# A change to a kernel

A Trainium2 kernel in raw Bass. Each change is traced through the code before it is run; then its result is given, and at the end why.

## The inputs

From the reference program:

~~~python
D_MODEL = 1024
BATCH = 1
SEQ = 128
DEPTH = 1
DEC_BATCH = 1
DEC_SEQ = 1024
PAST_LEN = 128
GRID_W = 64
N_DIR = 2
N_DN_HEADS = 8
DN_HEAD_DIM = 128
D_DN = N_DN_HEADS * DN_HEAD_DIM
D_RG = 1024
N_RG_BLOCKS = 8
RG_BLOCK = D_RG // N_RG_BLOCKS
D_MIX = D_DN + D_RG
CONV_W = 4
CONV_PAD_L = 2
CONV_PAD_R = CONV_W - 1 - CONV_PAD_L
CHUNK = 64
RG_C = 8.0
EPS = 1e-6
OFF_Z = 3 * D_DN
OFF_B = 4 * D_DN
OFF_A = OFF_B + N_DIR * N_DN_HEADS
OFF_RX = OFF_A + N_DIR * N_DN_HEADS
OFF_RG = OFF_RX + D_RG
D_IN = OFF_RG + D_RG
kernel_name = 'hybrid_deltanet_rglru_diffusion_step'
_drawn_inputs = setup_inputs
def setup_inputs(seed: int = 0) -> dict:
    key = jax.random.key(seed)
    ks = jax.random.split(key, 23)
    f32 = jnp.float32
    nrm = lambda k, shape, s: s * jax.random.normal(k, shape, f32)
    L = DEPTH
    dt = jnp.exp(jax.random.uniform(ks[14], (L, N_DIR, N_DN_HEADS), f32, math.log(1e-3), math.log(1e-1)))
    u = jax.random.uniform(ks[22], (L, N_DIR, D_RG), f32, 0.9, 0.999)
    log_sig = jnp.log(u) / RG_C
    return {
        'x_prompt': nrm(ks[0], (BATCH, SEQ, D_MODEL), 1.0),
        'x_sample': nrm(ks[1], (DEC_BATCH, DEC_SEQ, D_MODEL), 1.0),
        'state_delta': nrm(ks[2], (DEC_BATCH, L, N_DIR, N_DN_HEADS, DN_HEAD_DIM, DN_HEAD_DIM), 0.3),
        'state_rglru': nrm(ks[3], (DEC_BATCH, L, N_DIR, D_RG), 0.5),
        'c': nrm(ks[4], (DEC_BATCH, D_MODEL), 1.0),
        'c_ctx': nrm(ks[5], (D_MODEL,), 1.0),
        'ada_w': nrm(ks[6], (L, D_MODEL, 3 * D_MODEL), D_MODEL ** -0.5),
        'ada_b': nrm(ks[7], (L, 3 * D_MODEL), 0.02),
        'pre_norm_w': 1.0 + nrm(ks[8], (L, D_MODEL), 0.02),
        'post_norm_w': 1.0 + nrm(ks[9], (L, D_MODEL), 0.02),
        'w_in': nrm(ks[10], (L, D_MODEL, D_IN), D_MODEL ** -0.5),
        'w_out': nrm(ks[11], (L, D_MIX, D_MODEL), D_MIX ** -0.5),
        'dn_conv_w': nrm(ks[12], (L, CONV_W, 3 * D_DN), CONV_W ** -0.5),
        'dn_a_log': jnp.log(jax.random.uniform(ks[13], (L, N_DIR, N_DN_HEADS), f32, 1.0, 16.0)),
        'dn_dt_bias': dt + jnp.log(-jnp.expm1(-dt)),
        'dn_norm_w': 1.0 + nrm(ks[15], (L, DN_HEAD_DIM), 0.02),
        'rg_conv_w': nrm(ks[16], (L, CONV_W, D_RG), CONV_W ** -0.5),
        'rg_conv_b': nrm(ks[17], (L, D_RG), 0.01),
        'rg_w_r': nrm(ks[18], (L, N_DIR, N_RG_BLOCKS, RG_BLOCK, RG_BLOCK), RG_BLOCK ** -0.5),
        'rg_b_r': nrm(ks[19], (L, N_DIR, D_RG), 0.01),
        'rg_w_i': nrm(ks[20], (L, N_DIR, N_RG_BLOCKS, RG_BLOCK, RG_BLOCK), RG_BLOCK ** -0.5),
        'rg_b_i': nrm(ks[21], (L, N_DIR, D_RG), 0.01),
        'rg_lam': log_sig - jnp.log(-jnp.expm1(log_sig)),
    }
def setup_inputs(seed=0):
    import zlib
    import numpy as np
    out = dict(_drawn_inputs(seed))
    spreads = {}
    factors = {'state_delta': 4.599,
     'state_rglru': 5.957,
     'post_norm_w': 15.892,
     'dn_norm_w': 27.297,
     'rg_conv_b': 3.656,
     'rg_b_r': 44.057,
     'rg_b_i': 8.0}
    for name, (base, spread) in spreads.items():
        noise = np.random.default_rng([zlib.crc32(name.encode()), seed]).standard_normal(out[name].shape)
        drawn = base * np.exp(spread * noise) if base else spread * noise
        out[name] = __import__('jax').numpy.asarray(drawn.astype(out[name].dtype))
    for name, factor in factors.items():
        out[name] = (out[name] * factor).astype(out[name].dtype)
    return out
~~~

## The kernel

This version passes the check below. Parts that the changes do not touch are left out, as marked.

~~~python
import math
from contextlib import ExitStack
import numpy as np
import concourse.bass as bass
from concourse import mybir
ALU = mybir.AluOpType
ACT = mybir.ActivationFunctionType
AX = mybir.AxisListType
F32 = mybir.dt.float32
F32R = mybir.dt.float32r
P = 128
D = 1024
KT = D // P
HEADS = 8
NCH = 9
TOK = NCH * P
GAP = 2
TW = TOK + GAP
RAW = 2 + TW + 1
GROUPS = [(0, 386), (386, 384), (770, 384)]
DIRS = 2
INST = DIRS * NCH
# ... lines 23 to 25 left out
EPS = 1e-6
MASKED = -1e30
BLK = 32
SQ = BLK * BLK
# ... lines 30 to 33 left out
def col(c):
    return 0 if c == 0 else GAP + P * c
class Count:
    def __init__(self, sem, before, per_head):
        self.sem, self.before, self.per_head = sem, before, per_head
    def at(self, head, n):
        return head * self.per_head + (self.before + n)
    def prev(self, head, n):
        return self.at(head, n - self.per_head)
    def next(self, head, n):
        return self.at(head, n + self.per_head)
class Chain:
    def __init__(self, engine, sem):
        self.engine, self.sem, self.n = engine, sem, 0
# ... lines 48 to 59 left out
def hybrid_layer(nc, x_prompt, x_sample, state_delta, state_rglru, c, c_ctx, ada_w, ada_b, pre_norm_w,
# ... lines 61 to 64 left out
    with ctx:
        def sem(name):
            return ctx.enter_context(nc.semaphore(name))
        sizes = {
            "hT": KT * TW, "w": 2 * KT * P, "w_hi": 2 * KT * P, "hT_hi": KT * TW,
            "raw": 2 * RAW, "kq": 2 * TW, "vT": TW, "xf": TW, "decay": 2 * TOK,
            "nmat": 2 * TOK, "ktok": TOK, "vtok": TOK, "sub": 3 * SQ, "sub_tmp": 256, "Z": INST * P,
# ... lines 72 to 78 stand in the diff
        FIRST = sizes["hT"] + sizes["w"] + sizes["w_hi"]
        with ExitStack() as plain:
            hT, w_raw, w_hi = (plain.enter_context(nc.sbuf_tensor(n, [P, sizes[of]], kind))
# ... lines 82 to 92 left out
        at, off = {}, 0
# ... lines 94 to 96 left out
        def view(name, start=0, n=None):
            n = sizes[name] - start if n is None else n
            return arena[:, at[name] - FIRST + start:at[name] - FIRST + start + n]
# ... lines 100 to 103 left out
        raw = view("raw").rearrange("p (j t) -> p j t", j=2)
        kq = view("kq").rearrange("p (j t) -> p j t", j=2)
        kT, qT = kq[:, 0], kq[:, 1]
        vT = view("vT")
        xf = view("xf")
        decay = view("decay").rearrange("p (m i) -> p m i", i=P)
        nmat = view("nmat").rearrange("p (m i) -> p m i", i=P)
        ktok = view("ktok").rearrange("p (c d) -> p c d", d=P)
        vtok = view("vtok").rearrange("p (c d) -> p c d", d=P)
        sub = [view("sub", i * SQ, SQ) for i in range(3)]
        block_in, block_T = (s.rearrange("p (m c) -> p m c", c=BLK) for s in (sub[0], sub[2]))
        Z = view("Z").rearrange("p (m i) -> p m i", i=P)
        Zt = view("Zt").rearrange("p (m i) -> p m i", i=P)
        Qb = view("sub", SQ, 2 * 3 * 64).rearrange("p (b m i) -> p b m i", b=2, i=64)
        def pair_cols(t, m, odd):
            return t[:, m].rearrange("p (b t c) -> p b t c", t=2, c=BLK)[:, :, odd]
        sz, sg = view("sz"), view("sg")
        RA, RB, RC, RH = (view("rg", i * TW, TW) for i in range(4))
        rhs_v, vt, vd, S_new = (view("sub", 2 * SQ + 2 * P * i, 2 * P).rearrange("p (d v) -> p d v", d=2) for i in range(4))
# ... lines 123 to 128 stand in the diff
            spare += n
            return arena[:, spare - FIRST - n:spare - FIRST]
        tri = before_heads(2 * P).rearrange("p (d i) -> p d i", d=2)
        mask32 = view("mask32", 0, 4).rearrange("p (d b) -> p d b", d=2)
        mask64 = view("mask32", 4, 2)
        colsA, colsB = view("colsA"), view("colsB")
        ones = before_heads(P)
        ba = before_heads(NCH * 32).rearrange("p (c n) -> p c n", n=32)
        cols = {n: view(n).rearrange("p (c n) -> p c n", n=16) for n in ("cum", "beta", "eG", "edec", "gl")}
        cols["tot"] = before_heads(NCH * 16).rearrange("p (c n) -> p c n", n=16)
        o_tok = RA[:, 0:TOK].rearrange("p (c d) -> p c d", d=P)
        hc = view("head_cols")
        small = before_heads(88)
# ... lines 142 to 148 stand in the diff
        hcc = {n: hc[:, 100 + i * 10:100 + i * 10 + NCH]
               for i, n in enumerate(("ssk", "ssq", "rk2", "rkinv", "sso", "rstd", "epsq"))}
        st_rg = hc[:, 244:260].rearrange("p (d b) -> p d b", b=8)
# ... lines 152 to 169 left out
        square_out = view("rg", 3 * TW, D)
# ... lines 171 to 178 left out
        banks = [ctx.enter_context(nc.psum_tensor(f"bank{i}", [P, 512], F32)) for i in range(8)]
        scr_G = nc.dram_tensor("scr_G", (DIRS, HEADS, TOK), F32, kind="Internal").ap()
        scr_o = nc.dram_tensor("scr_o", (2 * HEADS, P, TOK), F32, kind="Internal").ap()
# ... lines 182 to 200 left out
        w_hi_made = Count(sem("w_hi_made"), 9, 6)
        w_lo_made = Count(sem("w_lo_made"), 9, 6)
        projected = Count(sem("projected"), 24, 18)
# ... lines 204 to 211 stand in the diff
        S_in = Count(sem("S_in"), 0, 2)
        wg_in = Count(sem("wg_in"), 0, 4)
        head_cols_made = Count(sem("head_cols_made"), 0, 4)
        masked = Count(sem("masked"), 0, 2)
        decay_exped = Count(sem("decay_exped"), 0, INST)
# ... lines 217 to 288 left out
        def _(sp):
            sp.dma_start(rowsA[0:96, :], dn_conv_w[0].rearrange("j (t p) -> (j t) p", p=P)).then_inc(rows_in, 16)
            sp.dma_start(rowsA[96:128, :], rg_conv_w[0].rearrange("j (t p) -> (j t) p", p=P)).then_inc(rows_in, 16)
            for first, src in ((B_C, c_ctx.rearrange("(k p) -> k p", p=P)), (B_C + 8, c[0].rearrange("(k p) -> k p", p=P)),
# ... lines 293 to 299 left out
                sp.dma_start(rowsB[first:first + src.shape[0], :], src).then_inc(rows_in, 16)
# ... lines 301 to 323 left out
            def load_w(slot, src):
                sp.dma_start(w_raw[:, slot], src).then_inc(w_loaded[slot].sem, 16)
# ... lines 326 to 337 left out
            def load_rows(head):
                for d in range(DIRS):
                    sp.dma_start(g_rows[:, d], scr_G[d, bd(head, 1), :].to_broadcast([P, TOK])).then_inc(decay_in.sem, 16)
# ... lines 341 to 344 left out
            def load_gates(head):
                for n, src in enumerate((rg_w_r[0, 0], rg_w_r[0, 1], rg_w_i[0, 0], rg_w_i[0, 1])):
                    sp.dma_start(wg[:, n], src[bd(head, 1)].rearrange("a k j -> (a k) j")).then_inc(wg_in.sem, 16)
# ... lines 348 to 362 left out
            def loads_a(b):
                load_tile(4, b)
                load_tile(5, b)
                sp.wait_ge(unblocked.sem, unblocked.next(b, 2))
# ... lines 367 to 426 left out
        def _(gp):
            own = Chain(gp, g_own)
            own(gp.memset(ident, 0.0))
            own(gp.affine_select(out=ident, in_=ident, compare_op=ALU.not_equal, fill=1.0, base=0,
                                 pattern=[[-1, P]], channel_multiplier=1))
            own(gp.memset(tri, 1.0))
            own(gp.affine_select(out=tri[:, 0], in_=tri[:, 0], compare_op=ALU.is_ge, fill=0.0, base=0,
                                 pattern=[[1, P]], channel_multiplier=-1))
# ... lines 435 to 440 stand in the diff
                    r = 2 * b + 1 - d
                    own(gp.memset(mask32[BLK * r:BLK * r + BLK, d, b:b + 1], 1.0))
            own(gp.memset(mask64[64:P, 0:1], 1.0))
# ... lines 444 to 448 left out
            own(gp.memset(sub[0], 0.0))
# ... lines 450 to 456 left out
            runs = [(0, 0, P), (P, P + GAP, TOK - P)]
            def head_col(n, to, head):
                gp.tensor_copy(hcv[to], chv[n][:, bd(head, 1)].rearrange("p a d c -> p (a d) c")).then_inc(head_cols_made.sem, 1)
            def masks(b):
                gp.wait_ge(decay_in.sem, decay_in.next(b, 2) * 16)
# ... lines 462 to 466 left out
            def phase_a(b):
# ... lines 468 to 470 left out
                gp.wait_ge(decay_exped.sem, decay_exped.next(b, INST))
# ... lines 472 to 505 left out
            def residual(buf, n):
                gp.wait_ge(xr_in[buf], n)
                for half, add in enumerate((pos_row_res[:, buf], pos_col_res)):
                    cc = slice(512 * half, 512 * half + 512)
                    gp.tensor_tensor(x_res[:, buf, cc], x_res[:, buf, cc], add, ALU.add).then_inc(xr_added, 1)
# ... lines 511 to 514 left out
        def _(pe):
            pe.wait_ge(consts_made, 1)
            pe.wait_ge(rows_in, 16 * 11)
            pe.transpose(banks[6][:, 0:P], rowsA, ident).then_inc(cols_turned, 1)
            pe.transpose(banks[7][:, 0:B_ROWS], rowsB[0:B_ROWS, :], ident[0:B_ROWS, 0:B_ROWS]).then_inc(cols_turned, 1)
            pe.wait_ge(silu_c_made, 1)
            for n in range(NCH):
                pe.wait_ge(x_normed, n + 1)
                for half in range(2):
                    if n:
                        pe.wait_ge((h_made_v, h_made_a)[half], 4 * n)
                    for k in range(4):
                        mm = pe.transpose(banks[6 + half][:, P * k:P * k + P],
                                          x_in[:, n % 2, P * (4 * half + k):P * (4 * half + k) + P], ident)
                    mm.then_inc(x_turned, 1)
                if n < KT:
                    pe.wait_ge(ada_in[n], 16)
                    for j in range(6):
                        mm = pe.matmul(banks[j][0:2, :], silu_c[:, :, n], adaw[:, n, 512 * j:512 * j + 512],
                                       start=(n == 0), stop=(n == KT - 1))
                        if n == KT - 1:
                            mm.then_inc(ada_done, 1)
            pe.wait_ge(h_made_v, 4 * NCH)
            for m in range(16):
                pe.wait_ge(mod_row_made, m // 4 + 1)
                mm = pe.transpose(banks[6][:, 2 * m:2 * m + 2], mod_row[0:2, P * m:P * m + P], ident[0:2, 0:2])
            mm.then_inc(mod_turned, 1)
# ... lines 542 to 547 left out
            for g, (o, n) in enumerate(GROUPS):
                pe.wait_ge(h_lo_made, KT * (2 + g) + 1)
                for k in range(KT):
                    mm = split_product(banks[5 + g][:, 0:n], k == 0, k == KT - 1, 1, k, slice(o, o + n))
                if g == 2:
                    mm.then_inc(ba_done, 1)
            def project_first(tile):
                pe.wait_ge(w_lo_made.sem, tile + 2)
                for g, (o, w) in enumerate(GROUPS):
# ... lines 557 to 559 left out
                    for k in range(KT):
                        mm = split_product(banks[n % 2][:, 0:w], k == 0, k == KT - 1, tile % 2, k, slice(o, o + w))
                    mm.then_inc(projected.sem, 1)
            def project(first, count, b):
                for u in range(first, first + count):
# ... lines 565 to 568 left out
                    if k == 0:
                        if n < 2:
                            pe.wait_ge(gate_tanh.sem, gate_tanh.at(b, 11 + n))
                        elif n >= 16:
                            pe.wait_ge(gate_tanh.sem, gate_tanh.next(b, n - 14))
# ... lines 574 to 576 left out
                    mm = split_product(proj_bank(n)[:, 0:w], k == 0, k == KT - 1, j % 2, k, slice(o, o + w))
                    if k == KT - 1:
                        mm.then_inc(projected.sem, 1)
            project_first(0)
            pe.wait_ge(baT_made, 3)
            for ch in range(NCH):
                mm = pe.transpose(banks[2][:, 32 * ch:32 * ch + 32], baT[0:32, col(ch):col(ch) + P], ident[0:32, 0:32])
            mm.then_inc(ba_turned, 1)
# ... lines 585 to 593 left out
            for d in range(DIRS):
                if d == 1:
                    pe.wait_ge(G_taken, 2)
                for ch in range(NCH):
                    mm = pe.matmul(banks[row_banks[d][ch // 4]][0:8, P * (ch % 4):P * (ch % 4) + P],
                                   g[:, ch, 8 * d:8 * d + 8], tri[:, d], start=True, stop=True)
                    if ch % 4 == 3 or ch == NCH - 1:
# ... lines 601 to 612 stand in the diff
                    for i in range(3):
                        mm = pe.transpose(banks[5 + n][:, P * i:P * i + P], o_tok[:, 3 * n + i], ident)
                    mm.then_inc(o_turned.sem, 1)
            def gate(i, b):
# ... lines 617 to 619 left out
                else:
                    pe.wait_ge(gate_tanh.sem, gate_tanh.next(b, i - 1))
                pe.matmul(banks[i % 2][:, 0:n], wg[:, 2 * of_input + d], xf[:, o:o + n], start=True, stop=True)\
                  .then_inc(gated.sem, 1)
            def phase_a(b, first=False):
                pe.wait_ge(silued.sem, silued.at(b, 3))
                if first:
                    pe.wait_ge(G_taken, 8)
# ... lines 628 to 641 stand in the diff
                                       kT[:, col(ch):col(ch) + P], kq[:, :, col(ch):col(ch) + P], start=True, stop=True)
                    mm.then_inc(scored.sem, 1)
                    if f == 2:
                        project(51, 5, b)
# ... lines 646 to 658 stand in the diff
                for i in range(3):
# ... lines 660 to 666 stand in the diff
                    if g >= 2:
                        pe.wait_ge(Q_taken.sem, Q_taken.at(b, 6 * level + g - 1))
                    elif level:
# ... lines 670 to 675 left out
                    for i in range(3):
                        m = 3 * g + i
                        cols_in = Zt[:, m, 64 * d:64 * d + 64] if level else pair_cols(Zt, m, d)
                        mm = pe.matmul(bank[:, 64 * i:64 * i + 64], nmat[:, m], cols_in, start=True, stop=True)
                    mm.then_inc(Q_done.sem, 1)
                def join32(g):
                    bank, d = 3 if g % 2 == 0 else 6, 0 if g < 3 else 1
# ... lines 683 to 687 left out
                    for i in range(3):
                        pe.matmul(banks[bank][:, 64 * i:64 * i + 64], Z[:, 3 * g + i], Qb[:, g % 2, i], start=True, stop=True)
                    for i in range(3):
                        mm = pe.matmul(banks[bank + 1][0:64, 64 * i:64 * i + 64], Qb[:, g % 2, i],
                                       pair_cols(Z, 3 * g + i, 1 - d), start=True, stop=True)
                    mm.then_inc(dZ_done.sem, 1)
                def join64(g):
                    bank = banks[3 if g % 2 == 0 else 6]
# ... lines 696 to 698 left out
                    r, to = (hi, lo) if g < 3 else (lo, hi)
                    for i in range(3):
                        mm = pe.matmul(bank[to, 64 * i:64 * i + 64], Qb[:, g % 2, i], Z[:, 3 * g + i, r], start=True, stop=True)
                    mm.then_inc(dZ_done.sem, 1)
# ... lines 703 to 772 left out
            pe.transpose(banks[7][0:16, 0:P], hc[:, 244:260], ident).then_inc(states_turned, 1)
            def out_tile(buf, n, first=False):
# ... lines 775 to 778 left out
                for half in range(2):
                    for k in range(16):
# ... lines 781 to 784 left out
                        for i, (a, b) in enumerate(((ot_hi, wo_hi), (ot_hi, wo_lo), (ot_lo, wo_hi))):
                            mm = pe.matmul(banks[2 * buf + half][:, :], a[:, buf, kk], b[:, k, cc],
                                           start=(k == 0 and i == 0), stop=(k == 15 and i == 2))
                mm.then_inc(y_done, 1)
# ... lines 789 to 795 left out
        def _(act):
# ... lines 797 to 799 left out
            def x_tile(buf, n):
# ... lines 801 to 805 left out
                act.activation(square_out, x_in[:, buf], ACT.Square, accum_out=x_ss[:, buf:buf + 1]).then_inc(x_squared, 1)
# ... lines 807 to 809 left out
                first = 0 if isinstance(n, int) and n == 0 else GAP + P * n
                for k in range(4):
                    act.activation(hT[:, 4 + k, bd(first, P)], banks[7][:, P * k:P * k + P], ACT.Copy).then_inc(h_made_a, 1)
# ... lines 813 to 821 left out
            def high_w(slot, loaded):
                act.wait_ge(w_loaded[slot].sem, loaded)
                act.activation(w_hi[:, slot], w_raw[:, slot], ACT.Copy).then_inc(w_hi_made.sem, 1)
            act.wait_ge(consts_made, 1)
            act.activation(hT_hi[:, :, P:P + GAP], hT[:, :, P:P + GAP], ACT.Copy).then_inc(h_hi_made, 1)
            for n, (s, o, w) in enumerate(SEGMENTS):
# ... lines 828 to 832 left out
                for k in range(KT):
# ... lines 834 to 837 left out
                    act.activation(hT_hi[:, k, o:o + w], hT[:, k, o:o + w], ACT.Copy).then_inc(h_hi_made, 1)
# ... lines 839 to 841 left out
            def take_first(n):
                o, w = GROUPS[n % 3]
                act.wait_ge(projected.sem, n + 1)
                act.activation(raw[:, n // 3 % 2, 2 + o:2 + o + w], banks[n % 2][:, 0:w], ACT.Copy).then_inc(proj_taken.sem, 1)
            def take_projection(n, b):
# ... lines 847 to 849 left out
                if j < 4:
                    if g == 0:
                        act.wait_ge(conv_done.sem, conv_done.at(b, j + 1))
                    act.activation(raw[:, j % 2, 2 + o:2 + o + w], proj_bank(n)[:, 0:w], ACT.Copy).then_inc(proj_taken.sem, 1)
                else:
# ... lines 855 to 858 left out
                    act.activation((sz, sg)[j - 4][:, o:o + w], proj_bank(n)[:, 0:w], ACT.Copy).then_inc(proj_taken.sem, 1)
# ... lines 860 to 881 left out
            for to, src in ((kT, RA), (qT, RB)):
                act.activation(to, src, ACT.Silu, scale=2.0).then_inc(silued.sem, 1)
            for n in range(9, 12):
# ... lines 885 to 890 stand in the diff
                                   accum_out=hcc["sso"][:, ch:ch + 1]).then_inc(o_squared.sem, 1)
            def take_gate(i, b):
                d, of_input, (o, n) = i // 6, i % 6 // 3, GROUPS[i % 3]
                to, bias = (RC, bi_h) if of_input else (RA, br_h)
                act.wait_ge(gated.sem, gated.at(b, i + 1))
                act.activation(to[:, o:o + n], banks[i % 2][:, 0:n], ACT.Tanh, scale=0.5, bias=bias[:, d:d + 1])\
# ... lines 897 to 902 left out
            def decay_squared(d, b):
                act.wait_ge(rg_t_made.sem, rg_t_made.at(b, 3 * d + 2))
                act.activation(RC, RA, ACT.Square).then_inc(rg_t_made.sem, 1)
# ... lines 906 to 908 left out
            def phase_a(b, first=False):
                for n in range(3):
                    act.wait_ge(turned.sem, turned.next(b, n + 1))
# ... lines 912 to 921 stand in the diff
                take_projection(6, b)
                act.wait_ge(head_cols_made.sem, head_cols_made.next(b, 1))
                if not first:
                    act.wait_ge(stepped.sem, stepped.at(b, 18))
                for d in range(DIRS):
                    act.wait_ge(masked.sem, masked.next(b, d + 1))
                    for ch in range(NCH):
                        m = NCH * d + ch
                        act.activation(decay[:, m], Zt[:, m], ACT.Exp, bias=hcv["ncum"][:, d, ch:ch + 1])\
# ... lines 931 to 933 left out
                act.wait_ge(ss_done.sem, ss_done.next(b, 1))
                act.activation(hcc["rkinv"], hcc["ssk"], ACT.Sqrt).then_inc(rk_root.sem, 1)
                if not first:
                    act.wait_ge(o_meaned.sem, o_meaned.at(b, 1))
                    act.activation(hcc["rstd"], hcc["rstd"], ACT.Sqrt).then_inc(o_rooted.sem, 1)
# ... lines 939 to 942 left out
                act.wait_ge(rk_root.sem, rk_root.next(b, 1))
                for n in range(3):
                    act.wait_ge(turned.sem, turned.next(b, 3 + n + 1))
                    for i in range(3):
                        c1 = 3 * n + i
                        act.activation(vtok[:, c1], banks[2 + n][:, P * i:P * i + P], ACT.Copy,
                                       scale=hcc["rkinv"][:, c1:c1 + 1]).then_inc(turn_taken.sem, 1)
                take_projection(11, b)
                high_w(1, w_loaded[1].at(b, 3) * 16)
                for n in (12, 13):
# ... lines 953 to 966 stand in the diff
                    act.wait_ge(oz_stored.sem, oz_stored.at(b, 1) * 16)
                for i in range(3):
                    first_gate(i, b)
                first_decay(b)
                take_projection(16, b)
                act.wait_ge(Zt_cleared.sem, Zt_cleared.next(b, 1))
                for d in range(DIRS):
                    src = block_T if d else block_in
                    act.wait_ge(unblocked.sem, unblocked.next(b, d + 1))
                    if d:
                        take_projection(17, b)
                    for q in range(4):
                        r = slice(BLK * q, BLK * q + BLK)
                        act.activation(Zt[r, NCH * d:NCH * d + NCH, r], src[r, NCH * d:NCH * d + NCH, :], ACT.Copy)\
                           .then_inc(Zt_placed.sem, 1)
            def joins(b, last=False):
                def take_joined(level, g):
                    act.wait_ge(dZ_done.sem, dZ_done.at(b, 6 * level + g + 1))
                    m = slice(3 * g, 3 * g + 3)
                    if level:
                        ps = banks[3 + 3 * (g % 2)][:, 0:3 * 64].rearrange("p (m i) -> p m i", i=64)
                        r, cc = (slice(0, 64), slice(64, P)) if g < 3 else (slice(64, P), slice(0, 64))
                        act.activation(Z[r, m, cc], ps[r], ACT.Copy).then_inc(dZ_taken.sem, 1)
                        return
                    for to, bank, below in ((Zt, 3, g < 3), (Z, 4, g >= 3)):
                        ps = banks[bank + 3 * (g % 2)][:, 0:3 * 64].rearrange("p (m i) -> p m i", i=64)
                        for n in (0, 1):
                            r, cc = (2 * n + 1, 2 * n) if below else (2 * n, 2 * n + 1)
                            r, cc, bc = (slice(BLK * i, BLK * i + BLK) for i in (r, cc, n))
                            act.activation(to[r, m, cc], ps[r if to is Zt else bc, :, bc], ACT.Copy).then_inc(dZ_taken.sem, 1)
# ... lines 997 to 1026 left out
            def scan(b, last=False):
                done = [0, 0]
                for step in range(NCH):
                    chunk = (step, step if step == 0 else NCH - step)
                    for to, scale in ((vd, "Pdec"), (vt, "Pk")):
                        if to is vd and step == NCH - 1:
                            continue
                        for d in range(DIRS):
                            act.wait_ge(solved.sem, solved.at(b, 2 * step + d + 1))
                            c1 = slice(chunk[d], chunk[d] + 1)
# ... lines 1037 to 1045 left out
                    if step == 3:
                        for x in (sz, sg):
                            act.activation(x, x, ACT.Silu).then_inc(silued.sem, 1)
# ... lines 1049 to 1054 left out
                if not last:
                    act.wait_ge(conv_done.sem, conv_done.at(b, 1))
                    act.wait_ge(KS_done.sem, KS_done.at(b, 16))
                    act.activation(kT, k_conv, ACT.Silu, scale=2.0).then_inc(silued.sem, 1)
                    take_projection(5, b)
# ... lines 1060 to 1065 stand in the diff
                o, n = GROUPS[i]
                act.wait_ge(gated.sem, gated.next(b, i + 1))
                act.activation(RA[:, o:o + n], banks[i % 2][:, 0:n], ACT.Tanh, scale=0.5, bias=br_h[:, 0:1])\
                   .then_inc(gate_tanh.sem, 1)
            def first_decay(b):
                act.wait_ge(gate_tanh.sem, gate_tanh.next(b, 3))
                act.activation(RB, RA, ACT.Tanh, scale=nc8_h[:, 0:1], bias=nc8_h[:, 0:1]).then_inc(rg_t_made.sem, 1)
                act.wait_ge(rg_t_made.sem, rg_t_made.next(b, 1))
                act.activation(RA, RA, ACT.Exp, scale=c8_h[:, 0:1], bias=c8_h[:, 0:1]).then_inc(rg_t_made.sem, 1)
                act.wait_ge(rg_t_made.sem, rg_t_made.next(b, 2))
                act.activation(RC, RA, ACT.Square).then_inc(rg_t_made.sem, 1)
            phase_a(-1, first=True)
# ... lines 1078 to 1084 left out
            act.activation(hcc["rstd"], hcc["rstd"], ACT.Sqrt).then_inc(o_rooted.sem, 1)
            def high_part(buf, n, loaded):
# ... lines 1087 to 1089 left out
                act.activation(ot_hi[:, buf], ot[:, buf], ACT.Copy).then_inc(ot_hi_made, 1)
            def y_tile(buf, n):
                act.wait_ge(y_done, n + 1)
                for half in range(2):
                    if not (isinstance(n, int) and n == 0 and half == 0):
                        act.wait_ge(y_squared, 2 * n + half)
                    act.activation(y_junk[:, 512 * half:512 * half + 512], banks[2 * buf + half][:, :], ACT.Square,
                                   accum_out=y_ss[:, 4 * buf + half:4 * buf + half + 1]).then_inc(y_squared, 1)
# ... lines 1098 to 1101 left out
            for k in range(16):
# ... lines 1103 to 1105 left out
                act.activation(wo_hi[:, k], wo[:, k], ACT.Copy).then_inc(wo_hi_made, 1)
# ... lines 1107 to 1118 left out
        def _(dve):
# ... lines 1120 to 1134 left out
            def x_tile(buf, n, loaded):
                prompt = isinstance(n, int) and n == 0
                dve.wait_ge(x_loaded[buf], loaded)
                if not prompt:
                    dve.tensor_tensor(x_in[:, buf], x_in[:, buf], pos[:, buf], ALU.add).then_inc(x_added, 1)
# ... lines 1140 to 1146 left out
                first = 0 if prompt else GAP + P * n
                for k in range(4):
                    dve.tensor_copy(hT[:, k, bd(first, P)], banks[6][:, P * k:P * k + P]).then_inc(h_made_v, 1)
# ... lines 1150 to 1160 left out
            for n in range(6):
                dve.tensor_tensor(mod_row[0:2, 512 * n:512 * n + 512], banks[n][0:2, :],
                                  ada_brow[0:2, 512 * n:512 * n + 512], ALU.add).then_inc(mod_row_made, 1)
            dve.wait_ge(mod_turned, 1)
            m_ps = banks[6][:, 0:32].rearrange("p (m s) -> p s m", s=2)
            for s in range(2):
                dve.scalar_tensor_tensor(mod_ab[:, s], m_ps[:, s, 8:16], 1.0, colsB[:, B_PRE:B_PRE + 8],
                                         ALU.add, ALU.mult).then_inc(mod_made, 1)
# ... lines 1169 to 1270 left out
            def rg_piece(what, d, b):
                if what == "u":
                    dve.wait_ge(rg_t_made.sem, rg_t_made.at(b, 3 * d + 3))
                    dve.scalar_tensor_tensor(RB, RC, 1.0, RB, ALU.add, ALU.mult).then_inc(rg_u_made.sem, 1)
                elif what == "ix":
                    dve.wait_ge(gate_tanh.sem, gate_tanh.at(b, 6 * d + 6))
                    dve.scalar_tensor_tensor(RC, RC, 1.0, xf, ALU.add, ALU.mult).then_inc(rg_ix_made.sem, 1)
                elif what == "bx":
                    dve.wait_ge(rg_ix_made.sem, rg_ix_made.at(b, d + 1))
                    dve.wait_ge(rg_root.sem, rg_root.at(b, d + 1))
                    dve.tensor_tensor(RB, RB, RC, ALU.mult).then_inc(rg_bx_made.sem, 1)
# ... lines 1282 to 1292 left out
                elif what == "sum":
                    dve.wait_ge(rg_scanned.sem, rg_scanned.at(b, 6))
                    dve.tensor_tensor(RH, RH, RC, ALU.add).then_inc(rg_out_made.sem, 1)
                else:
                    dve.wait_ge(rg_out_made.sem, rg_out_made.at(b, 1))
                    dve.wait_ge(silued.sem, silued.at(b, 2))
                    dve.tensor_tensor(RH, RH, sg, ALU.mult).then_inc(rg_out_made.sem, 1)
            def norm_o(b):
                dve.wait_ge(o_rooted.sem, o_rooted.at(b, 1))
                own(dve.reciprocal(hcc["rstd"], hcc["rstd"]))
                dve.tensor_tensor(o_tok, o_tok, hcc["rstd"].unsqueeze(2).to_broadcast([P, NCH, P]), ALU.mult)\
                   .then_inc(o_normed.sem, 1)
            def mean_o(b):
                dve.wait_ge(o_squared.sem, o_squared.at(b, NCH))
                dve.scalar_tensor_tensor(hcc["rstd"], hcc["sso"], 1.0 / P, hcc["epsq"], ALU.mult, ALU.add)\
                   .then_inc(o_meaned.sem, 1)
            def gate_o(b):
                for n, a, to, z0, w in ((0, 0, 0, 0, P), (0, P, P, P + GAP, 2 * P), (1, 0, 3 * P, 3 * P + GAP, 3 * P),
                                        (2, 0, 6 * P, 6 * P + GAP, 3 * P)):
                    dve.wait_ge(o_turned.sem, o_turned.at(b, n + 1))
                    dve.scalar_tensor_tensor(oz[:, to:to + w], banks[5 + n][:, a:a + w], colsB[:, B_NW:B_NW + 1],
                                             sz[:, z0:z0 + w], ALU.mult, ALU.mult).then_inc(oz_made.sem, 1)
            def phase_a(b, first=False):
                dve.wait_ge(proj_taken.sem, proj_taken.at(b, 6))
                for t in range(4):
# ... lines 1318 to 1325 stand in the diff
                own.later(dve.tensor_scalar(neg_Pk, hcv["Pk"], -1.0, None, ALU.mult))
                dve.tensor_tensor(hcv["Pdec"], hcv["Pk"], chv["edec"][:, bd(b + 1, 1)].rearrange("p a d c -> p (a d) c"),
                                  ALU.mult).then_inc(ss_done.sem, 1)
                low_w(1, w_lo_made.at(b, 4))
                own.settle()
                for f, bank in enumerate(SCORE_BANKS):
                    dve.wait_ge(scored.sem, scored.next(b, f + 1))
                    n = 2 if f < 4 else 1
                    ps = banks[bank][:, 0:2 * P * n].rearrange("p (c j t) -> p c j t", j=2, t=P)
                    cs = slice(2 * f, 2 * f + n)
                    for d in range(DIRS):
                        for i in range(n):
                            m = NCH * d + 2 * f + i
                            dve.wait_ge(decay_exped.sem, decay_exped.next(b, m + 1))
                            dve.scalar_tensor_tensor(nmat[:, m], ps[:, i, 0], neg_Pk[:, d, 2 * f + i:2 * f + i + 1],
                                                     decay[:, m], ALU.mult, ALU.mult).then_inc(scores_taken.sem, 1)
                    dve.wait_ge(scores_taken.sem, scores_taken.next(b, 6 * f + 2 * n))
                    for d in range(DIRS):
                        dve.tensor_tensor(dview[:, d, cs], ps[:, :, 1], dview[:, d, cs], ALU.mult).then_inc(scores_taken.sem, 1)
                dve.wait_ge(scores_taken.sem, scores_taken.next(b, 28))
                if not first:
# ... lines 1347 to 1369 left out
                dve.transpose(sub[2].rearrange("p (m a) -> p a m", a=BLK), X).then_inc(unblocked.sem, 1)
                dve.wait_ge(unblocked.sem, unblocked.next(b, 2))
# ... lines 1372 to 1379 left out
            def joins(b, last=False):
                for slot in range(12):
# ... lines 1382 to 1385 left out
                    ps = banks[2 + 3 * (g % 2)][:, 0:3 * 64].rearrange("p (m i) -> p m i", i=64)
                    if slot < 6:
                        blocks = mask32[:, g // 3].unsqueeze(1).unsqueeze(3).to_broadcast([P, 3, 2, BLK])
                        dve.tensor_tensor(Qb[:, g % 2].rearrange("p m (b c) -> p m b c", c=BLK),
                                          ps.rearrange("p m (b c) -> p m b c", c=BLK), blocks, ALU.mult)\
                           .then_inc(Q_taken.sem, 1)
                    else:
                        dve.tensor_scalar(Qb[:, g % 2], ps, mask64[:, g // 3:g // 3 + 1], None, ALU.mult)\
                           .then_inc(Q_taken.sem, 1)
                    if slot == 1:
                        place_Z(1)
# ... lines 1397 to 1403 stand in the diff
                        continue
                    if slot in K_TAP_AT:
                        if slot == 5:
# ... lines 1407 to 1411 left out
            def scan(b, last=False):
# ... lines 1413 to 1433 left out
                for step in range(NCH):
                    chunk = (step, step if step == 0 else NCH - step)
                    if step:
                        for d in range(DIRS):
                            dve.wait_ge(KS_done.sem, KS_done.at(b, 2 * step - 2 + d + 1))
                            c1 = slice(chunk[d], chunk[d] + 1)
                            dve.scalar_tensor_tensor(rhs_v[:, d], banks[2 + d][:, 0:P], hcv["negeG"][:, d, c1],
                                                     vtok[:, chunk[d]], ALU.mult, ALU.add).then_inc(rhs_made.sem, 1)
                        for d in range(DIRS):
                            ch, c1 = chunk[d], slice(chunk[d], chunk[d] + 1)
# ... lines 1444 to 1447 left out
                            else:
                                if d == 0:
                                    dve.wait_ge(o_made.sem, o_made.at(b, 2 * step - 1))
                                dve.scalar_tensor_tensor(o_tok[:, ch], banks[6 + d][:, 0:P], hcv["negeG"][:, d, c1],
                                                         o_tok[:, ch], ALU.mult, ALU.add).then_inc(qS_taken.sem, 1)
# ... lines 1453 to 1461 left out
                    if step < NCH - 1:
                        for d in range(DIRS):
# ... lines 1464 to 1468 left out
                            ch = chunk[d]
                            dve.scalar_tensor_tensor(S[:, d], S[:, d], hcv["gl"][:, d, ch:ch + 1], banks[4 + d][:, 0:P],
                                                     ALU.mult, ALU.add).then_inc(S_made.sem, 1)
                    for d in range(DIRS):
                        ch = chunk[d]
# ... lines 1474 to 1495 left out
            def y_tile(buf, n, s):
                first = isinstance(n, int) and n < 2
# ... lines 1498 to 1500 left out
                dve.tensor_scalar(ss(2), ss(2), 1.0 / D, EPS, ALU.mult, ALU.add).then_inc(y_meaned, 1)
# ... lines 1502 to 1570 left out
~~~

## The check

Each version is built for the chip and then run in the instruction-level simulator with its race detector on. The run must end, and the outputs must be finite and agree with the reference within bounds. A version can fail by a data race, a semaphore race, a deadlock, NaN or inf, wrong values, a read of memory that it has not written, or a refusal by the build. The simulator fills memory that was never written with NaN and refuses most reads of bytes that still belong to an earlier tile.

## Change 1, to the kernel above

~~~diff
--- before.py
+++ after.py
@@ -72,7 +72,7 @@
             "Zt": INST * P, "sz": TW, "sg": TW, "rg": 4 * TW,
             "wg": 4 * P, "mask32": 6, "colsA": P, "colsB": P, "cum": NCH * 16,
             "beta": NCH * 16, "eG": NCH * 16, "edec": NCH * 16, "gl": NCH * 16,
-            "ident": P, "head_cols": 280, "neg_Pk": INST,
+            "ident": P, "one": 1, "head_cols": 280, "neg_Pk": INST,
         }
         total = sum(sizes.values())
         W_WORDS, OT_WORDS = 2 * HEADS * D, 2 * 2 * HEADS * P
@@ -123,6 +123,7 @@
         S = view("sub_tmp").rearrange("p (d v) -> p d v", d=2)
         wg = view("wg").rearrange("p (n j) -> p n j", n=4)
         ident = view("ident")
+        one = view("one")
         spare = at["rg"] + 2 * TW
         def before_heads(n):
             nonlocal spare
@@ -142,7 +143,7 @@
         assert spare <= at["rg"] + 4 * TW
         oz = RC[:, 0:TOK]
         k_conv, q_conv, v_conv = vT, view("nmat", 0, TW), RB
-        k_squares, q_squares, o_squares = view("sub", SQ, TOK), RH[:, 0:TOK], RC[:, 0:TOK]
+        k_squares, q_squares, o_squares = view("nmat", 0, TW), RH, RC[:, 0:TOK]
         hcv = {n: hc[:, i * 20:i * 20 + INST].rearrange("p (d c) -> p d c", d=2)
                for i, n in enumerate(("ncum", "negeG", "Pk", "Pdec", "gl"))}
         neg_Pk = view("neg_Pk").rearrange("p (d c) -> p d c", d=2)
@@ -204,8 +205,9 @@
         proj_taken = Count(sem("proj_taken"), 24, 18)
         conv_done = Count(sem("conv_done"), 4, 4)
         silued = Count(sem("silued"), 3, 5)
-        turned = Count(sem("turned"), 0, 9)
-        turn_taken = Count(sem("turn_taken"), 0, 30)
+        turned = Count(sem("turned"), 0, 8)
+        turn_taken = Count(sem("turn_taken"), 0, 14)
+        kq_squared = Count(sem("kq_squared"), 0, 2)
         ss_done = Count(sem("ss_done"), 0, 2)
         rk_root = Count(sem("rk_root"), 0, 1)
         decay_in = Count(sem("decay_in"), 0, 2)
@@ -435,6 +437,7 @@
             own(gp.affine_select(out=tri[:, 1], in_=tri[:, 1], compare_op=ALU.is_ge, fill=0.0, base=0,
                                  pattern=[[-1, P]], channel_multiplier=1))
             own(gp.memset(ones, 1.0))
+            own(gp.memset(one, 1.0))
             own(gp.memset(view("mask32"), 0.0))
             for d in range(DIRS):
                 for b in range(2):
@@ -601,12 +604,18 @@
                         mm.then_inc(Grow_done, 1)
             project_first(2)
             project_first(3)
-            def turn(src, to):
+            def turn(src, to, squares=None):
                 for n, bank in enumerate(to):
                     for i in range(3):
                         ch = 3 * n + i
                         mm = pe.transpose(banks[bank][:, P * i:P * i + P], src[:, col(ch):col(ch) + P], ident)
+                    if squares is not None and n == 2:
+                        mm = sum_squares(squares, banks[bank][:, 3 * P:3 * P + NCH])
                     mm.then_inc(turned.sem, 1)
+            def sum_squares(squares, out):
+                for ch in range(NCH):
+                    mm = pe.matmul(out[:, ch:ch + 1], squares[:, col(ch):col(ch) + P], one, start=True, stop=True)
+                return mm
             def turn_o(b):
                 pe.wait_ge(o_normed.sem, o_normed.at(b, 1))
                 for n in range(3):
@@ -628,14 +637,15 @@
                 else:
                     pe.wait_ge(vnew_made.sem, vnew_made.at(b, 34))
                     pe.wait_ge(S_made.sem, S_made.at(b, 16))
-                turn(kT, (2, 3, 4))
+                pe.wait_ge(kq_squared.sem, kq_squared.next(b, 1))
+                turn(kT, (2, 3, 4), vT if first else k_squares)
                 project(48, 3, b)
                 pe.wait_ge(silued.sem, silued.at(b, 4))
                 if not first:
                     pe.wait_ge(o_made.sem, o_made.at(b, 17))
                 for f, bank in enumerate(SCORE_BANKS):
                     if f >= 3:
-                        pe.wait_ge(turn_taken.sem, turn_taken.next(b, (4, 8)[f - 3]))
+                        pe.wait_ge(turn_taken.sem, turn_taken.next(b, f - 2))
                     for i in range(2 if f < 4 else 1):
                         ch = 2 * f + i
                         mm = pe.matmul(banks[bank][:, 2 * P * i:2 * P * i + 2 * P].rearrange("p (j t) -> p j t", j=2),
@@ -646,13 +656,14 @@
                 project(56, 32, b)
                 pe.wait_ge(silued.sem, silued.at(b, 5))
                 pe.wait_ge(scores_taken.sem, scores_taken.next(b, 28))
-                pe.wait_ge(turn_taken.sem, turn_taken.next(b, 12))
+                pe.wait_ge(turn_taken.sem, turn_taken.next(b, 4))
                 turn(v_conv, (2, 3, 4))
                 if not first:
                     turn_o(b)
                 project(88, 24, b)
-                pe.wait_ge(turn_taken.sem, turn_taken.next(b, 21))
-                turn(qT, (2, 3, 4))
+                pe.wait_ge(turn_taken.sem, turn_taken.next(b, 13))
+                pe.wait_ge(kq_squared.sem, kq_squared.next(b, 2))
+                sum_squares(q_squares, banks[2][:, 0:NCH]).then_inc(turned.sem, 1)
                 project(112, 16, b)
                 pe.wait_ge(wg_in.sem, wg_in.next(b, 4) * 16)
                 pe.wait_ge(conv_done.sem, conv_done.at(b, 3))
@@ -660,7 +671,7 @@
                     gate(i, b)
                 project(128, 16, b)
             def joins(b, last=False):
-                pe.wait_ge(turn_taken.sem, turn_taken.at(b, 30))
+                pe.wait_ge(turn_taken.sem, turn_taken.at(b, 14))
                 pe.wait_ge(oz_made.sem, oz_made.prev(b, 4))
                 def q_products(level, g):
                     bank = banks[2 if g % 2 == 0 else 5]
@@ -885,6 +896,8 @@
                 take_first(n)
             high_w(0, 48)
             act.wait_ge(grounds_made, 1)
+            act.wait_ge(silued.sem, 1)
+            act.activation(vT, kT, ACT.Square).then_inc(kq_squared.sem, 1)
             def square_o(chunks, b):
                 for ch in chunks:
                     act.activation(o_squares[:, P * ch:P * ch + P], o_tok[:, ch], ACT.Square,
@@ -912,10 +925,6 @@
                     ps = banks[2 + n]
                     act.activation(ktok[:, 3 * n:3 * n + 3], ps[:, 0:3 * P].rearrange("p (c d) -> p c d", d=P),
                                    ACT.Copy).then_inc(turn_taken.sem, 1)
-                    for i in range(3):
-                        c1 = 3 * n + i
-                        act.activation(k_squares[:, P * c1:P * c1 + P], ps[:, P * i:P * i + P], ACT.Square,
-                                       accum_out=hcc["ssk"][:, c1:c1 + 1]).then_inc(turn_taken.sem, 1)
                 high_w(1, (w_loaded[1].at(b, 2) if not first else 4) * 16)
                 act.wait_ge(conv_done.sem, conv_done.at(b, 4))
                 act.activation(v_conv, v_conv, ACT.Silu, scale=2.0).then_inc(silued.sem, 1)
@@ -953,14 +962,11 @@
                     take_projection(n, b)
                 if not first:
                     act.wait_ge(rg_stored.sem, rg_stored.at(b, 2) * 16)
-                for n in range(3):
-                    act.wait_ge(turned.sem, turned.next(b, 6 + n + 1))
-                    for i in range(3):
-                        c1 = 3 * n + i
-                        act.activation(q_squares[:, P * c1:P * c1 + P], banks[2 + n][:, P * i:P * i + P], ACT.Square,
-                                       accum_out=hcc["ssq"][:, c1:c1 + 1]).then_inc(turn_taken.sem, 1)
+                act.activation(q_squares, qT, ACT.Square).then_inc(kq_squared.sem, 1)
                 for n in (14, 15):
                     take_projection(n, b)
+                act.wait_ge(turned.sem, turned.next(b, 7))
+                act.activation(hcc["ssq"], banks[2][:, 0:NCH], ACT.Copy).then_inc(turn_taken.sem, 1)
                 act.wait_ge(head_cols_made.sem, head_cols_made.next(b, 4))
                 if not first:
                     act.wait_ge(o_turned.sem, o_turned.at(b, 3))
@@ -1060,6 +1066,8 @@
                     act.wait_ge(conv_done.sem, conv_done.at(b, 2))
                     act.wait_ge(qS_done.sem, qS_done.at(b, 16))
                     act.activation(qT, q_conv, ACT.Silu, scale=2.0).then_inc(silued.sem, 1)
+                    act.wait_ge(silued.sem, silued.at(b, 4))
+                    act.activation(k_squares, kT, ACT.Square).then_inc(kq_squared.sem, 1)
                 act.wait_ge(o_made.sem, o_made.at(b, 17))
                 square_o((2, 7, 1, 8), b)
             def first_gate(i, b):
@@ -1318,8 +1326,9 @@
                     conv(3, v_conv, b + 1, t)
                 if not first:
                     mean_o(b)
-                dve.wait_ge(turn_taken.sem, turn_taken.next(b, 12))
-                own(dve.tensor_scalar(hcc["ssk"], hcc["ssk"], EPS, None, ALU.add))
+                dve.wait_ge(turned.sem, turned.next(b, 3))
+                dve.tensor_scalar(hcc["ssk"], banks[4][:, 3 * P:3 * P + NCH], EPS, None, ALU.add).then_inc(turn_taken.sem, 1)
+                dve.wait_ge(turn_taken.sem, turn_taken.next(b, 4))
                 own(dve.reciprocal(hcc["rk2"], hcc["ssk"]))
                 own(dve.tensor_tensor(hcv["Pk"], chv["beta"][:, bd(b + 1, 1)].rearrange("p a d c -> p (a d) c"),
                                       hcc["rk2"].unsqueeze(1).to_broadcast([P, DIRS, NCH]), ALU.mult))
@@ -1397,7 +1406,7 @@
                     if slot in RG_AT:
                         rg_piece(*RG_AT[slot], b)
                     if slot == 10:
-                        dve.wait_ge(turn_taken.sem, turn_taken.at(b, 30))
+                        dve.wait_ge(turn_taken.sem, turn_taken.at(b, 14))
                         dve.tensor_scalar(hcc["epsq"], hcc["ssq"], P * EPS, P * EPS * EPS, ALU.mult, ALU.add)\
                            .then_inc(ss_done.sem, 1)
                     if last:
~~~

### Trace

1. The hunks, in diff order.
- `sizes` gains `"one": 1`, one fp32 word per partition, between `ident` and `head_cols`.
- `one = view("one")`, a [P, 1] SBUF operand.
- `k_squares` becomes `view("nmat", 0, TW)`. `q_squares` becomes all of `RH`.
- `turned` goes from 9 to 8 per head and `turn_taken` from 30 to 14. New `kq_squared` has 2 per head.
- GpSimd gets `memset(one, 1.0)`.
- PE `turn` takes `squares` and writes `banks[4][:, 384:393]`. `sum_squares` is new.
- PE `phase_a`: wait on `kq_squared`, score waits `f - 2`, v waits 4, q waits 13. Three q transposes are replaced by `sum_squares` into `banks[2][:, 0:9]`.
- PE `joins`: wait 14.
- ACT: `Square` of kT into vT at the start, of qT into RH in `phase_a`, and of kT into nmat at the end of `scan`. The old squares are removed, and a copy of `banks[2]` to `ssq` is added.
- DVE: `ssk` now comes from `banks[4]`. Waits become `turned.next(b, 3)`, `turn_taken` 4 and 14.

2. `one`. Growth is 4 bytes per partition, and fp32 alignment holds. It is memset once through `own`, beside `ident` and `ones`, in arena space of its own rather than the `before_heads` space reused by RC. PE's first wait is `consts_made`; the line incrementing it is left out, but `one` is set in the same run of memsets as `ones` and the masks. A [P, 1] moving operand with a [P, 128] stationary operand gives [128, 1] in PSUM: squares.T @ one, the sum over the feature partitions for each token. That is the wanted `ssk[token, ch]`. The operands are SBUF in and PSUM out, legal for TensorE.

3. Is the first `k_squares`, written into vT, sound? ACT does `act.wait_ge(silued.sem, 1)` and then squares kT. `silued` is `Count(.., 3, 5)`, so `at(-1, 3)` = -5 + 6 = 1, which is the kT Silu. PE waits `kq_squared.next(-1, 1)` = 0*2 + 1 = 1, which this Square supplies. vT is next written by the k taps of `joins(0)` on DVE. DVE has by then waited `turned.next(-1, 3)`, after the PE reads. What vT's bytes held during setup depends on lines left out.

4. Later `k_squares` in nmat, which is also `q_conv`. ACT's Silu reads `q_conv` and then comes `act.wait_ge(silued.sem, silued.at(b, 4))`, the increment of that Silu. So the read is complete and kT (`at(b, 3)`) is written. DVE overwrites nmat in the score loop only after waiting `turned.next(b, 3)`. This closes if that count means what it says; see step 7.

5. `q_squares` in RH. The wait `rg_stored.at(b, 2) * 16` stands above it. qT was written by an earlier ACT Silu. PE waits `silued.at(b, 4)` before its scores, and ACT later waits for projections issued after them, so the write is ordered before this read. PE waits `kq_squared.next(b, 2)`: 2 for b = -1, 4 for b = 0. Supply is one k square and one q square per head, so 2 per head is right. DVE reaches RH in `joins`, whose slots follow PE's wait on `turn_taken` 14, itself after ACT's wait for the q sum. That closes it.

6. Count of `turn_taken`. For k: 3 ACT copies plus 1 DVE `tensor_scalar` = 4. For v: 3 x 3 = 9, giving 13. For ssq: 1, giving 14. `Count(.., 0, 14)` and the waits 4, 13 and 14 agree.

7. Count of `turned`. In `turn`, `mm.then_inc(turned.sem, 1)` stands in the `n` loop, so each call gives 3 increments. The call to `sum_squares` inside it only replaces `mm` and adds no increment.
- `turn(kT, ...)` gives 3, `turn(v_conv, ...)` gives 3.
- `sum_squares(q_squares, ...).then_inc(turned.sem, 1)` gives 1.

The total is 7. The old code gave 3 + 3 + 3 = 9, exactly its old constant, so no left-out increment was part of that count. `turn_o` uses `o_turned`. The new constant is 8. Does something supply an eighth? The printed added lines contain none, and ACT's last wait is `turned.next(b, 7)`.

8. Values for b = -1: `next(-1, k)` = k. The waits 1, 2, 3 for k, 4, 5, 6 for v and 7 for q are all met. The first `phase_a` completes with `turned` = 7.

9. Values for b = 0: `next(0, k)` = 8 + k. PE's k turn moves the semaphore to 8, 9, 10.
- ACT for n = 0 waits 9, met by the second group. For n = 1 it waits 10, met by the third. For n = 2 it waits 11.
- DVE waits `turned.next(0, 3)` = 11 before `ssk`.

The eleventh increment is the first group of `turn(v_conv, ...)`. PE reaches it only after `silued.at(0, 5)`, `scores_taken.next(0, 28)` and `turn_taken.next(0, 4)` = 18.

10. Can PE get there? `silued.at(0, 5)` is the v Silu on ACT, issued after the n = 2 copy that waits for 11. `scores_taken` comes from DVE's score loop, which lies after DVE's wait for 11. `turn_taken` 18 needs both ACT's third copy and DVE's `ssk`. Each of the three is behind the wait for 11. No engine can move: PE waits on ACT and DVE, and both wait on PE. Earlier PE waits hold too: f = 3 and f = 4 need `turn_taken` 15 and 16, supplied by ACT's first two copies. PE may stop even sooner in `project`, whose bank hand-over needs ACT. The result is the same.

11. One more place: bank 4. After `turned.next(b, 3)`, ACT copies `banks[4][:, 0:384]` while DVE reads `banks[4][:, 384:393]`, with no wait between them. The Trainium skill (PSUM) counts two engines reading one bank and quadrant at once as a collision. Both accesses are reads, so no data is overwritten. Whether the race detector reports a read against a read does not follow from the printed code. This overlap would be possible already at b = -1, depending on timing.

12. Weighing. The cycle in steps 9 and 10 is certain on every schedule at the second `phase_a`: `turned` makes 7 steps per head while its waits advance by 8. The shared read of bank 4 comes earlier but is only possible and hurts no stored value, so it ranks second. The forecast is a deadlock on `turned` in the phase that prepares the second head.

Verdict before the run: it deadlocks (chance of passing: 2 in 100).

### Result

The version failed with a data race.

~~~text
PsumBankConflict: PSUM bank conflict (core 0): Activation READ(bank4) and the earlier DVE READ(bank4) both use PSUM bank 4, partitions 0-31, and nothing orders them: the earlier instruction is DVE instruction #203 and engine Activation is only synchronized with DVE instructions through #193.
Prior Instruction I-5129 : DVE TensorScalarPtr wait:S[turned]>=3 out=[dt.float32@arena_set+39657:[[39855, 128], [1, 9]]] in=[dt.float32@bank4_set+384:[[512, 128], [1, 9]], 0.000001] op0=AluOpType.add reverse0=False op1=AluOpType.bypass reverse1=False apply_transpose=False is_tensor_scalar_addr=False is_scalar_tensor_tensor=False is_tensor_tensor_scan=False negate_second_output=False  update:S[turn_taken]++1
Current Instruction I-3870 : ACT Activation wait:S[turned]>=3 out=[dt.float32@arena_set+21538:[[39855, 128], [1, 384]]] in=[dt.float32@bank4_set:[[512, 128], [1, 384]], 0, 1, 0] func=ActivationFunctionType.Copy  update:S[turn_taken]++1
~~~

## Trying a fix

Step 11 found this: DVE instruction #203 and Activation I-3870 both wait `turned` >= 3 and read bank 4. DVE must wait for ACT's third copy, `turn_taken` 3. The deadlock of steps 7 to 10 would follow, so `turned` becomes 7 per head.

~~~diff
--- before.py
+++ after.py
@@ -206,5 +206,5 @@
         conv_done = Count(sem("conv_done"), 4, 4)
         silued = Count(sem("silued"), 3, 5)
-        turned = Count(sem("turned"), 0, 8)
+        turned = Count(sem("turned"), 0, 7)
         turn_taken = Count(sem("turn_taken"), 0, 14)
         kq_squared = Count(sem("kq_squared"), 0, 2)
@@ -1327,5 +1327,5 @@
                 if not first:
                     mean_o(b)
-                dve.wait_ge(turned.sem, turned.next(b, 3))
+                dve.wait_ge(turn_taken.sem, turn_taken.next(b, 3))
                 dve.tensor_scalar(hcc["ssk"], banks[4][:, 3 * P:3 * P + NCH], EPS, None, ALU.add).then_inc(turn_taken.sem, 1)
                 dve.wait_ge(turn_taken.sem, turn_taken.next(b, 4))
~~~

ACT's three copies give `turn_taken` 1, 2 and 3 without DVE; DVE then reads bank 4 and gives 4, which PE awaits before the v transposes. PE's waits for 1 and 2 now count only ACT copies. Seven per head matches 3 + 3 + 1. The remaining risk lies in later heads, never reached so far: the reuse of `nmat` and `RH` for squares, and left-out lines. The printed waits order both, so passing is likely. Chance of passing: 85 in 100.

The patched version passed the check.

The run confirms the two hunks together; neither was tried alone, and the version was not run on a chip. The patch cures the conflict and gives up only the overlap of DVE's read with ACT's copies. That the stall on `turned` would have followed rests on the count, not on a run. "The printed waits order both" goes too far: for `RH` the slot waits of `joins` are left out.

## Why change 1 failed

PSUM readers on two engines need an order by bank and quadrant, even in disjoint columns. Before the change ACT alone drained the k transposes, and DVE took `ssk` from SBUF after `turn_taken` 12. A chip would be harmed too if the reads overlap: the Trainium skill's PSUM page measures a ScalarE read with a VectorE read as raising `PSUM_COLLISION`, and says colliding reads mostly return wrong data.

The trace in hindsight. Step 11 found this exact pair, including that b = -1 reaches it, then left it open with "Both accesses are reads, so no data is overwritten", and step 12 added that it "hurts no stored value". The page cited there counts reads against reads, and wrong data from a colliding read would be stored in `ktok` or `ssk`. Step 12 also ranked the pair second as "only possible". But the missing order stands in the code on every schedule, and it lies in the first `phase_a`, before the count of steps 7 to 10 can stop anything.

The count itself is right, and the wait for 11 at b = 0 would be stuck behind the v turn. That deadlock was not run, since the conflict came first; the patched version removes it with `Count(sem("turned"), 0, 7)`. Step 6's total of 14 still holds there. But step 6 left out PE's waits for 1 and 2. In change 1 no printed wait orders DVE's increment of `turn_taken` after ACT's first two copies, so at b = -1 it could stand in for one of them and let PE pass before the copy that it was to await. The run did not report this, and the patch removes it too. Where steps 3 and 4 rest on DVE's wait for `turned`, the patched version reaches the same order through ACT's third copy, which follows that count.

Step 1 miscounts one thing, without effect on the forecast: `turn(qT, (2, 3, 4))` made nine transposes in three groups, not three transposes.

To carry over. When a change gives a second engine an access to a PSUM bank that another engine uses, look for an order between the two by bank and quadrant. Without one, treat even read against read in disjoint columns of the same bank and quadrant as a conflict.
